# A change to a kernel

A Trainium2 kernel in Tile. Each change is traced through the code before it is run; then its result is given, and at the end why.

## The reference

~~~python
import numpy as np
def setup_inputs():
    batch, n_heads, seq, head_dim = 8, 12, 1024, 64
    return {
        "attn_weights": np.random.randn(batch, n_heads, seq, seq).astype(np.float32),
        "v": np.random.randn(batch, n_heads, seq, head_dim).astype(np.float32),
    }
def reference(attn_weights: np.ndarray, v: np.ndarray) -> np.ndarray:
    return np.einsum('bhqs,bhsd->bhqd', attn_weights, v).astype(np.float32)
import numpy as _np_drawn
_drawn = setup_inputs
def setup_inputs():
    _np_drawn.random.seed(5946337)
    return _drawn()
~~~

## The kernel

This version passes the check below.

~~~python
from contextlib import ExitStack
import concourse.bass as bass
import concourse.tile as tile
from concourse import bass_utils, mybir
from concourse.bass import ds, ts
from concourse._compat import with_exitstack
@with_exitstack
def kernel_body(
    ctx: ExitStack,
    tc: tile.TileContext,
    attn_weights: bass.AP,
    v: bass.AP,
    out: bass.AP,
):
    nc = tc.nc
    fp32 = mybir.dt.float32
    bf16 = mybir.dt.bfloat16
    PE, DVE, ACT = (getattr(mybir.EngineType, x) for x in ("PE", "DVE", "Activation"))
    B, H, Q, S = attn_weights.shape
    D = v.shape[-1]
    NH = B * H
    P = 128
    VH = 4
    VP = P // VH
    G = Q // VP // 2
    GH = G // 2
    HP = P // 2
    KW = S // (2 * P)
    SB = S // P
    VB = S // VP // SB
    NV = NH // VH
    NU = 2 * NV
    HELD_FROM = NV - 8
    BY_SYNC = NV - 4
    RING = 5
    NO = 2 * RING
    HALVED = NU - 2
    def slot(q):
        return q % NO
    attn_q = attn_weights.rearrange("b (hq four) (p r) s -> (b hq) (four p) (r s)", four=VH, p=VP)
    out_q = out.rearrange("b (hq four) (p r) d -> (b hq) (four p) (r d)", four=VH, p=VP)
    out_2 = out.rearrange("b h q d -> (b h) q d").rearrange(
        "(hq two four) (p r) d -> hq (four p) two (r d)", two=2, four=VH, p=VP
    )
    v_2 = v.rearrange("b h q d -> (b h) q d").rearrange(
        "(hq two four) (p r) d -> hq (four p) two (r d)", two=2, four=VH, p=VP
    )
    def on_dve(g):
        return g % 8 in (0, 2, 4, 5, 7)
    def count_of(g):
        return sum(on_dve(x) == on_dve(g) for x in range(g + 1))
    PER_DVE = sum(on_dve(g) for g in range(G))
    PER_ACT = G - PER_DVE
    with tc.tile_critical(no_gpsimd_drain=True):
        sem = tc.alloc_semaphore
        sb = lambda name, shape, dt: nc.alloc_sbuf_tensor(name, shape, dt).ap()
        ident = sb("ident", [P, P], fp32)
        spread = sb("spread", [P, VB, P], bf16)
        abf = [sb(f"abf{i}", [P, G, S], bf16) for i in range(2)]
        at = sb("at", [P, G, KW, P, 2], bf16)
        vr = sb("vr", [P, 2, VB, SB * D], bf16)
        vbf = sb("vbf", [P, SB, VH, D], bf16)
        ot = sb("ot", [P, GH, P], fp32)
        osb = sb("osb", [P, NO, 2 * G, D], fp32)
        v32 = osb[:, ds(NO - 2, 2)].rearrange("p n r d -> p (n r d)")
        bank = [nc.alloc_psum_tensor(f"bank{i}", [P, 512], fp32).ap() for i in range(8)]
        pt = [b.rearrange("p (k j) -> p k j", k=KW) for b in bank[:4]]
        po = bank[4:6]
        px = bank[6:8]
        s_abf = [sem(f"s_abf{i}") for i in range(2)]
        s_second = {n: sem(f"s_second{n}") for n in range(HALVED, NU)}
        s_v0, s_v = sem("s_v0"), sem("s_v")
        s_osb = [sem(f"s_osb{i}") for i in range(2)]
        s_held, s_end = sem("s_held"), sem("s_end")
        s_t = {True: sem("s_t_dve"), False: sem("s_t_act")}
        s_sp = [sem("s_sp_dve"), sem("s_sp_act")]
        s_m = [sem("s_m_dve"), sem("s_m_act")]
        s_back = sem("s_back")
        s_cp = [sem(f"s_cp{g}") for g in range(G - 4)]
        s_last = [sem("s_last_dve"), sem("s_last_act")]
        s_ot = [sem(f"s_ot{h}") for h in range(2)]
        s_vbf = [sem(f"s_vbf{h}") for h in range(2)]
        s_out, s_fin = sem("s_out"), [sem("s_fin0"), sem("s_fin1")]
        s_memset, s_const, s_vr = sem("s_memset"), sem("s_const"), sem("s_vr")
        s_half, s_free = sem("s_half"), sem("s_free")
        pe = nc.tensor
        def transpose_g(a, g, n):
            if g >= 4:
                pe.wait_ge(s_cp[g - 4], n)
            words = a[:, g].bitcast(fp32).rearrange("p (c k) -> p k c", k=KW)
            for k in range(KW):
                last = pe.matmul(
                    out=pt[g % 4][:, k],
                    lhsT=words[:, k],
                    rhs=ident,
                    is_transpose=True,
                    start=(k == 0),
                    stop=(k == KW - 1),
                )
            last.then_inc(s_t[on_dve(g)])
        def spread_v(two, banks):
            for h, ps in enumerate(banks):
                rows = ds(h * VP, VP)
                for b in range(VB):
                    last = pe.matmul(
                        out=ps,
                        lhsT=spread[rows, b],
                        rhs=vr[rows, two, b],
                        start=(b == 0),
                        stop=(b == VB - 1),
                    )
                last.then_inc(s_sp[h % 2])
        def transpose_back(parts=((0, 4, px[0]), (4, 4, px[1]))):
            for j0, jn, ps in parts:
                for j in range(jn):
                    last = pe.matmul(
                        out=ps[:, ds(j * P, P)],
                        lhsT=ot[:, j0 + j],
                        rhs=ident,
                        is_transpose=True,
                        start=(j == 0),
                        stop=(j == jn - 1),
                    )
                last.then_inc(s_back)
        def multiply(outs, h, half):
            n = 0
            for kw in range(KW):
                for par in range(2):
                    last = pe.matmul(
                        out=outs,
                        lhsT=vbf[:, 2 * kw + par, h],
                        rhs=at[:, ds(half * GH, GH), kw, ds(h * VP, VP), par],
                        start=(n == 0),
                        stop=(n == SB - 1),
                    )
                    n += 1
            return last
        def wait_both(s, n):
            for x in s:
                pe.wait_ge(x, n)
        def pe_unit(i, n, loaded, it):
            pe.wait_ge(*loaded)
            for g in range(G):
                if g == GH:
                    pe.wait_ge(s_half, n)
                transpose_g(abf[i], g, n)
            wait_both(s_ot, n)
            if i == 0:
                pe.wait_ge(s_vr, it)
                odd = pe.snap((it - 1) % 2)
                with pe.If(odd > 0):
                    spread_v(1, po + px)
                with pe.Else():
                    spread_v(0, po + px)
                wait_both(s_vbf, it * 2)
            transpose_back()
            wait_both(s_last, n)
            for hp in range(2):
                for h in range(2):
                    for half in range(2):
                        outs = po[hp][ds(half * D, D), ds(h * GH * VP, GH * VP)]
                        last = multiply(outs, 2 * hp + h, half)
                last.then_inc(s_m[hp])
        pe.wait_ge(s_const, 1 + VH)
        with nc.Fori(1, NV + 1, 1, engines=(PE,)) as it:
            loaded = pe.snap(it * 16)
            second = pe.snap(it * 2)
            first = pe.snap(second - 1)
            pe_unit(0, first, (s_abf[0], loaded), it)
            pe_unit(1, second, (s_abf[1], loaded), it)
        wait_both(s_ot, NU + 1)
        transpose_back()
        def engine(dve):
            eng = nc.vector if dve else nc.scalar
            copy = nc.vector.tensor_copy if dve else nc.scalar.copy
            per = PER_DVE if dve else PER_ACT
            e = 0 if dve else 1
            def spread_copy(h, ps, count):
                eng.wait_ge(s_sp[e], count)
                copy(
                    out=vbf[:, :, h], in_=ps.rearrange("p (k d) -> p k d", k=SB)
                ).then_inc(s_vbf[e])
            def back_copy(rows, j0, jn, ps, count):
                eng.wait_ge(s_back, count)
                return copy(
                    out=rows.rearrange("p (half j) d -> p j half d", half=2)[:, ds(j0, jn)],
                    in_=ps[:, ds(0, jn * P)].rearrange("p (j half d) -> p j half d", half=2, d=D),
                )
            def back_copies(rows, count, free=None):
                if free is not None:
                    eng.wait_ge(s_free, free)
                for k in range(2):
                    last = back_copy(rows, 4 * k, 4, px[k], count + k + 1)
                last.then_inc(s_out)
            def copy_g(g, count):
                eng.wait_ge(s_t[dve], count)
                ins = copy(
                    out=at[:, g].rearrange("c k j two -> c (k j two)"),
                    in_=bank[g % 4].bitcast(bf16),
                )
                if g < G - 4:
                    ins.then_inc(s_cp[g])
                elif g == (G - 1 if dve else G - 2):
                    ins.then_inc(s_last[e])
            def product(count):
                eng.wait_ge(s_m[e], count)
                copy(
                    out=ot.rearrange("c j (h p) -> c h j p", h=VH)[:, ds(2 * e, 2)],
                    in_=po[e].rearrange("c (h j p) -> c h j p", h=2, j=GH),
                ).then_inc(s_ot[e])
            mine = [g for g in range(G) if on_dve(g) == dve]
            def unit(n, base, rows, free):
                of_t, of_sp, of_back, of_m = base
                for g in mine:
                    copy_g(g, of_t + (n * per + count_of(g)))
                if n % 2 == 0:
                    spread_copy(e, po[e], of_sp + (n + 1))
                    spread_copy(2 + e, px[e], of_sp + (n + 2))
                if not dve:
                    back_copies(rows, of_back + 2 * n, free)
                product(of_m + (n + 1))
            un = 2 if dve else 4
            with nc.Fori(1, 2 * NV // un + 1, 1, engines=(DVE if dve else ACT,)) as it:
                base = [eng.snap(it * (un * k) - un * k) for k in (per, 1, 2, 1)]
                if not dve:
                    free = eng.snap(it + 0)
                    this = eng.snap((it - 1) % RING * 2)
                    last = eng.snap((it + (RING - 2)) % RING * 2)
                for n in range(un):
                    rows = None
                    if not dve:
                        at_slot = last + 1 if n == 0 else this + (n - 1) // 2
                        rows = osb[:, ds(at_slot, 1), ds((n - 1) % 2 * G, G)].rearrange(
                            "p one r d -> p (one r) d"
                        )
                    unit(n, base, rows, free if n == 1 and not dve else None)
            k = 1 - e
            rows = osb[:, slot(NV - 1), ds(G, G)]
            back_copy(rows, 4 * k, 4, px[k], 2 * NU + k + 1).then_inc(s_fin[k])
        nc.vector.memset(ident, 0.0).then_inc(s_memset)
        nc.vector.memset(spread, 0.0).then_inc(s_memset)
        for h in range(2):
            nc.vector.memset(ot[:, :, ds(h * HP, HP)], 0.0).then_inc(s_ot[h])
        nc.vector.wait_ge(s_v0, 16 * 4)
        nc.vector.tensor_copy(out=vr.rearrange("p two b x -> p (two b x)"), in_=v32).then_inc(s_vr, 2)
        engine(True)
        engine(False)
        pool = nc.gpsimd
        def load_attn(n):
            pieces = [(0, G)] if n < HALVED else [(0, GH), (GH, GH)]
            for g0, gn in pieces:
                pool.dma_start(
                    out=abf[n % 2][:, ds(g0, gn)].rearrange("p g s -> p (g s)"),
                    in_=attn_q[n // 2][:, ds((n % 2 * G + g0) * S, gn * S)],
                ).then_inc(s_abf[n % 2] if g0 == 0 else s_second[n], 16)
        def load_v(iv):
            pool.dma_start(
                out=vr.rearrange("p two b x -> p two (b x)"), in_=v_2[iv]
            ).then_inc(s_v, 16)
        def store(q, fours, eng, done):
            eng.wait_ge(s_out, 2 * (q + fours) + 1)
            at_slot = osb[:, ds(slot(q), fours)].rearrange("p n r d -> p n (r d)")
            eng.dma_start(
                out=out_2[q // 2] if fours == 2 else out_q[q],
                in_=at_slot if fours == 2 else at_slot[:, 0],
                **({"single_packet": True} if eng is pool else {}),
            ).then_inc(done, 16)
        def store_2(q):
            store(q, 2, pool, s_osb[q // 2 % 2] if q < HELD_FROM else s_held)
        load_attn(0)
        load_attn(1)
        pool.wait_ge(s_memset, 2)
        pool.affine_select(
            out=ident,
            in_=ident,
            compare_op=mybir.AluOpType.not_equal,
            fill=1.0,
            base=0,
            pattern=[[-1, P]],
            channel_multiplier=1,
        ).then_inc(s_const)
        for h in range(VH):
            pool.wait_ge(s_const, h + 1)
            pool.affine_select(
                out=spread[ds(h * VP, VP)],
                in_=spread[ds(h * VP, VP)],
                compare_op=mybir.AluOpType.not_equal,
                fill=1.0,
                base=0,
                pattern=[[1, VB], [-1, P]],
                channel_multiplier=VB,
            ).then_inc(s_const)
        for n in range(NU - 2):
            q, i = n // 2, n % 2
            if i == 0 and q % 2 == 1 and q + 1 < NV:
                for s in s_sp:
                    pool.wait_ge(s, 2 * q + 2)
                load_v((q + 1) // 2)
            pool.wait_ge(s_t[True], (n + 1) * PER_DVE)
            load_attn(n + 2)
            if i == 0 and q % 2 == 0 and 0 < q <= HELD_FROM:
                store_2(q - 2)
        for q in range(HELD_FROM, BY_SYNC, 2):
            store_2(q)
        pool.drain()
        v32_2 = v32.rearrange("p (two x) -> p two x", two=2)
        for two, p0, pn in ((0, 0, P), (1, 0, 96), (1, 96, 22), (1, 118, 10)):
            nc.sync.dma_start(
                out=v32_2[ds(p0, pn), two], in_=v_2[0][ds(p0, pn), two]
            ).then_inc(s_v0, 16)
        nc.sync.sem_inc(s_free, RING)
        for n in range(-2, NU - 2):
            if n + 2 < HALVED:
                nc.sync.wait_ge(s_abf[n % 2], 16 * ((n + 2) // 2 + 1))
            else:
                nc.sync.wait_ge(s_second[n + 2], 16)
            nc.sync.sem_inc(s_half)
            if n >= 0 and n % 2 == 0:
                q = n // 2
                if q % 2 == 1 and q + 1 < NV:
                    nc.sync.wait_ge(s_v, 16 * ((q + 1) // 2))
                    nc.sync.sem_inc(s_vr, 2)
                if q % 2 == 1 and 1 < q <= HELD_FROM:
                    nc.sync.wait_ge(s_osb[(q - 3) // 2 % 2], 16 * ((q - 3) // 4 + 1))
                    nc.sync.sem_inc(s_free)
        store(NV - 4, 2, nc.sync, s_end)
        store(NV - 2, 1, nc.sync, s_end)
        rows = osb[:, slot(NV - 1)].rearrange("p (u half j) d -> p u half j d", u=2, half=2)
        outs = out_q[NV - 1].rearrange("p (u half j d) -> p u half j d", u=2, half=2, j=GH)
        nc.sync.wait_ge(s_out, NU)
        nc.sync.dma_start(out=outs[:, 0], in_=rows[:, 0]).then_inc(s_end, 16)
        for k in range(2):
            nc.sync.wait_ge(s_fin[k], 1)
            js = ds(4 * k, 4)
            nc.sync.dma_start(out=outs[:, 1, :, js], in_=rows[:, 1, :, js]).then_inc(s_end, 16)
        for k in range(2):
            nc.sync.wait_ge(s_osb[k], 16 * (HELD_FROM // 4))
        nc.sync.wait_ge(s_held, 16 * (BY_SYNC - HELD_FROM) // 2)
        nc.sync.wait_ge(s_end, 16 * 5)
_INS = ['attn_weights', 'v']
_OUTS = [((8, 12, 1024, 64), 'float32')]
def kernel(**inputs):
    import numpy as _np
    import concourse.bacc as _bacc
    import concourse.tile as _tile
    from concourse import mybir as _mybir
    from concourse.bass_utils import run_bass_kernel_spmd as _run
    nc = _bacc.Bacc("TRN2", target_bir_lowering=False, num_devices=1)
    arrays, args = {}, []
    for name in _INS:
        a = _np.ascontiguousarray(inputs[name])
        if a.dtype.kind in "iu":
            a = a.astype(_np.int64)
        arrays[f"in_{name}_dram"] = a
        args.append(nc.dram_tensor(f"in_{name}_dram", a.shape, _mybir.dt.from_np(a.dtype), kind="ExternalInput").ap())
    for i, (shape, dtype) in enumerate(_OUTS):
        dt = _mybir.dt.from_np(_np.dtype(dtype))
        args.append(nc.dram_tensor(f"out_{i}_dram", shape, dt, kind="ExternalOutput").ap())
    with _tile.TileContext(nc) as tc:
        kernel_body(tc, *args)
    r = _run(nc, [arrays], core_ids=[0])
    got = tuple(r.results[0][f"out_{i}_dram"] for i in range(len(_OUTS)))
    return got[0]
~~~

## The check

Each version is built for the chip and then run in the instruction-level simulator with its race detector on. The run must end, and the outputs must be finite and agree with the reference within bounds. A version can fail by a data race, a semaphore race, a deadlock, NaN or inf, wrong values, a read of memory that it has not written, or a refusal by the build. The simulator fills memory that was never written with NaN and refuses most reads of bytes that still belong to an earlier tile. Tile gives a tile its slot at its first write; tiles of one tag take their slots in the order in which the code first writes them, while other ready work may be reordered; a deadlock over slots is found when the kernel is built. The race detector takes semaphore waits and drains, with what follows from them, as order. Queue order serves between TensorE's matmuls and transposes, except in the row-tile case below; on another engine it does not order a compute instruction's write after an earlier compute instruction's read, whatever the distance. It also counts as data races, when nothing orders them, two engines on one PSUM bank and 32-partition quadrant, reads included; two matmuls from different row tiles of one tiling mode into one bank and quadrant; and two Pool instructions in which different Q7 cores both read or both write the same 16 partitions, the cores being counted from each operand's start partition. A wait on an engine's compute instruction covers its earlier compute instructions. Most reads of SBUF or PSUM bytes last written under another tensor's name are refused, padding included.

## Change 1, to the kernel above

~~~diff
--- before.py
+++ after.py
@@ -70,7 +70,7 @@
         s_abf = [sem(f"s_abf{i}") for i in range(2)]
         s_second = {n: sem(f"s_second{n}") for n in range(HALVED, NU)}
         s_v0, s_v = sem("s_v0"), sem("s_v")
-        s_osb = [sem(f"s_osb{i}") for i in range(2)]
+        s_osb = sem("s_osb")
         s_held, s_end = sem("s_held"), sem("s_end")
         s_t = {True: sem("s_t_dve"), False: sem("s_t_act")}
         s_sp = [sem("s_sp_dve"), sem("s_sp_act")]
@@ -246,6 +246,11 @@
         engine(True)
         engine(False)
         pool = nc.gpsimd
+        def load_attn_of(hq, i):
+            pool.dma_start(
+                out=abf[i].rearrange("p g s -> p (g s)"),
+                in_=attn_q[ds(hq, 1), :, ds(i * G * S, G * S)].rearrange("one p x -> (one p) x"),
+            ).then_inc(s_abf[i], 16)
         def load_attn(n):
             pieces = [(0, G)] if n < HALVED else [(0, GH), (GH, GH)]
             for g0, gn in pieces:
@@ -255,7 +260,8 @@
                 ).then_inc(s_abf[n % 2] if g0 == 0 else s_second[n], 16)
         def load_v(iv):
             pool.dma_start(
-                out=vr.rearrange("p two b x -> p two (b x)"), in_=v_2[iv]
+                out=vr.rearrange("p two b x -> p two (b x)"),
+                in_=v_2[ds(iv, 1)].rearrange("one p two x -> (one p) two x"),
             ).then_inc(s_v, 16)
         def store(q, fours, eng, done):
             eng.wait_ge(s_out, 2 * (q + fours) + 1)
@@ -265,8 +271,6 @@
                 in_=at_slot if fours == 2 else at_slot[:, 0],
                 **({"single_packet": True} if eng is pool else {}),
             ).then_inc(done, 16)
-        def store_2(q):
-            store(q, 2, pool, s_osb[q // 2 % 2] if q < HELD_FROM else s_held)
         load_attn(0)
         load_attn(1)
         pool.wait_ge(s_memset, 2)
@@ -290,18 +294,34 @@
                 pattern=[[1, VB], [-1, P]],
                 channel_multiplier=VB,
             ).then_inc(s_const)
-        for n in range(NU - 2):
-            q, i = n // 2, n % 2
-            if i == 0 and q % 2 == 1 and q + 1 < NV:
-                for s in s_sp:
-                    pool.wait_ge(s, 2 * q + 2)
-                load_v((q + 1) // 2)
+        def pool_eight(t, slot_at, four, three, stored):
+            for n in range(4):
+                if n == 2:
+                    for x in s_sp:
+                        pool.wait_ge(x, four + 4)
+                    load_v(t + 1)
+                pool.wait_ge(s_t[True], three + (n + 1) * PER_DVE)
+                load_attn_of(2 * t + (n + 2) // 2, n % 2)
+                if n == 0 and slot_at is not None:
+                    pool.wait_ge(s_out, four + 1)
+                    pool.wait_ge(s_osb, stored)
+                    pool.dma_start(
+                        out=out_2[ds(t - 1, 1)].rearrange("one p two x -> (one p) two x"),
+                        in_=osb[:, ds(slot_at, 2)].rearrange("p n r d -> p n (r d)"),
+                        single_packet=True,
+                    ).then_inc(s_osb, 16)
+        pool_eight(0, None, 0, 0, None)
+        with nc.Fori(1, HELD_FROM // 2 + 1, 1, engines=(mybir.EngineType.Pool,)) as it:
+            slot_at = pool.snap((it - 1) % RING * 2)
+            four, three = (pool.snap(it * (4 * x)) for x in (1, PER_DVE))
+            pool_eight(it, slot_at, four, three, pool.snap(it * 16 - 16))
+        for t in range(HELD_FROM // 2 + 1, NV // 2 - 1):
+            pool_eight(t, None, 4 * t, 4 * t * PER_DVE, None)
+        for n in range(NU - 4, NU - 2):
             pool.wait_ge(s_t[True], (n + 1) * PER_DVE)
             load_attn(n + 2)
-            if i == 0 and q % 2 == 0 and 0 < q <= HELD_FROM:
-                store_2(q - 2)
         for q in range(HELD_FROM, BY_SYNC, 2):
-            store_2(q)
+            store(q, 2, pool, s_held)
         pool.drain()
         v32_2 = v32.rearrange("p (two x) -> p two x", two=2)
         for two, p0, pn in ((0, 0, P), (1, 0, 96), (1, 96, 22), (1, 118, 10)):
@@ -309,20 +329,26 @@
                 out=v32_2[ds(p0, pn), two], in_=v_2[0][ds(p0, pn), two]
             ).then_inc(s_v0, 16)
         nc.sync.sem_inc(s_free, RING)
-        for n in range(-2, NU - 2):
-            if n + 2 < HALVED:
-                nc.sync.wait_ge(s_abf[n % 2], 16 * ((n + 2) // 2 + 1))
-            else:
-                nc.sync.wait_ge(s_second[n + 2], 16)
-            nc.sync.sem_inc(s_half)
-            if n >= 0 and n % 2 == 0:
-                q = n // 2
-                if q % 2 == 1 and q + 1 < NV:
-                    nc.sync.wait_ge(s_v, 16 * ((q + 1) // 2))
-                    nc.sync.sem_inc(s_vr, 2)
-                if q % 2 == 1 and 1 < q <= HELD_FROM:
-                    nc.sync.wait_ge(s_osb[(q - 3) // 2 % 2], 16 * ((q - 3) // 4 + 1))
-                    nc.sync.sem_inc(s_free)
+        def relay(to, of, n, by=1):
+            nc.sync.wait_ge(of, n)
+            nc.sync.sem_inc(to, by)
+        def relays_of(four, eight, stored):
+            for n in range(4):
+                relay(s_half, s_abf[n % 2], four + 16 * (2 + n // 2))
+                if n == 2:
+                    relay(s_vr, s_v, eight + 16, 2)
+                    if stored is not None:
+                        relay(s_free, *stored)
+        for i in range(2):
+            relay(s_half, s_abf[i], 16)
+        relays_of(0, 0, None)
+        with nc.Fori(1, HELD_FROM // 2, 1, engines=(mybir.EngineType.SP,)) as it:
+            four, eight = (nc.sync.snap(it * x) for x in (32, 16))
+            relays_of(four, eight, (s_osb, eight))
+        for t in range(HELD_FROM // 2, NV // 2 - 1):
+            relays_of(32 * t, 16 * t, None)
+        for n in range(HALVED, NU):
+            relay(s_half, s_second[n], 16)
         store(NV - 4, 2, nc.sync, s_end)
         store(NV - 2, 1, nc.sync, s_end)
         rows = osb[:, slot(NV - 1)].rearrange("p (u half j) d -> p u half j d", u=2, half=2)
@@ -333,8 +359,7 @@
             nc.sync.wait_ge(s_fin[k], 1)
             js = ds(4 * k, 4)
             nc.sync.dma_start(out=outs[:, 1, :, js], in_=rows[:, 1, :, js]).then_inc(s_end, 16)
-        for k in range(2):
-            nc.sync.wait_ge(s_osb[k], 16 * (HELD_FROM // 4))
+        nc.sync.wait_ge(s_osb, 16 * (HELD_FROM // 2))
         nc.sync.wait_ge(s_held, 16 * (BY_SYNC - HELD_FROM) // 2)
         nc.sync.wait_ge(s_end, 16 * 5)
 _INS = ['attn_weights', 'v']
~~~

### Trace

1. The diff in order.
   - `s_osb` becomes one semaphore instead of two.
   - `load_attn_of(hq, i)` is new: it loads `abf[i]` from `attn_q` at an index that may be in a register.
   - `load_v` slices `v_2` with `ds(iv, 1)`.
   - `store_2` is removed.
   - The Pool loop over n becomes `pool_eight`: t = 0, a register loop, static trips, and two last loads. It touches `s_sp`, `s_t[True]`, `s_out`, `s_osb`, `s_abf`, `s_v`, `s_second`, `osb`, `abf` and `vr`.
   - The held stores call `store(..., s_held)`.
   - The SP loop becomes `relay`/`relays_of` with a register loop. It touches `s_half`, `s_vr`, `s_free`, `s_abf`, `s_second`, `s_v` and `s_osb`.
   - The final wait on `s_osb` is merged.

2. Constants: NH = 96, NV = 24, NU = 48, HELD_FROM = 16, BY_SYNC = 20, RING = 5, NO = 10, HALVED = 46, G = 16. `on_dve` takes five of each eight groups, so PER_DVE = 10.

3. Coverage of Pool units. The old loop ran n = 0..45. `pool_eight(t)` covers 4t..4t+3. t = 0 gives 0..3, the loop `Fori(1, 9)` gives t = 1..8 (4..35), and `range(9, 11)` gives 36..43. `range(44, 46)` finishes with `load_attn(46)` and `load_attn(47)`, both halved. The last load by `load_attn_of` is unit 45, below HALVED, so no unit that needs `s_second` is loaded whole.

4. Indices of the loads. Absolute unit 4t+n+2 has q = 2t+(n+2)//2 and buffer n%2, exactly `load_attn_of(2 * t + (n + 2) // 2, n % 2)`. At t = 8, n = 3 this is q = 18, i = 1, unit 37, the successor of unit 35 by two. The free range is i*16384 for 16384 of 32768 elements. In the merge `(one p)`, only a size-1 axis is folded into the partitions, which were already one dimension in `attn_q`. The shape is [128, 16384], as in `abf[i]`.

5. Does a load overwrite `abf` while PE still reads it? The wait is `three + (n + 1) * PER_DVE`, with three = 40t. At t = 5, n = 1 it is 220 = (21+1)*10, for unit 21. Group 15 has 15 % 8 = 7, a DVE group, so the last count of a unit comes from its last transpose group on PE. A wait on an engine's compute instruction covers its earlier compute instructions. The reads of that buffer are finished.

6. V loads. The old condition fell at q = 2t+1 with wait 2q+2 = 4t+4 and index t+1. The new lines give `four + 4` and `load_v(t + 1)`, at n == 2 and before the attention load, in the old place. The last is t = 10, index 11, of 12 entries. Both `s_sp` counters cover the PE reads of `vr` for that pair, so the write is ordered after them.

7. Stores. Trip t writes `out_2[t-1]` from slots (t-1)%5*2 and the next. t = 1 uses slots 0, 1; t = 5 uses 8, 9; t = 6 uses 0, 1; t = 8 uses 4, 5. `slot(2(t-1))` gives the same. The wait `four + 1` equals 2(q+2)+1 for q = 2(t-1): t = 1 gives 5, t = 8 gives 33. Eight stores cover q = 0..14; `s_held` takes q = 16 and 18. SP then stores 20, 22 and 23.

8. Can the single `s_osb` be met by the wrong store? The Trainium skill's DMA page warns that two DMAs in flight on one semaphore can fill a count early. Here `pool.wait_ge(s_osb, stored)` precedes each store with stored = 16(t-1): 0 at t = 1, 16 at t = 2, 112 at t = 8. A store is therefore issued only when all earlier ones are complete, and never two are in flight. A value of 16k can come only from the first k stores. Removing the alternating semaphores is paid for by that wait.

9. Does that extra wait stall Pool for ever? The previous store DMA was already issued and waits on nothing, so it lands. The `s_out` wait at t needs ACT's unit 4t, whose attention was loaded at Pool unit 4t-2, before the wait. ACT's trip t+1 reaches unit 4t before its own `s_free` wait (taken at n == 1), and needs only `s_free` >= t from trip t. SP supplies 5 at once. For t = 8, ACT needs 8 = 5+3, so stores 1..3, done on Pool before t = 8. No cycle.

10. SP relays. The old wait for unit 4t+n+2 was 16*((4t+n+2)//2+1) = 32t+16*(2+n//2), which is `four + 16 * (2 + n // 2)` with four = 32t. The two initial relays wait for 16. t = 0, then `Fori(1, 8)` gives t = 1..7, then 8..10, then `s_second[46]` and `[47]`. Increments of `s_half`: 2+44+2 = 48 = NU.
    `s_vr` follows `s_v` >= 16t+16: 16 at t = 0, 176 at t = 10, eleven V loads in all.

11. `s_free`. The old trips were q = 3..15, t = 1..7, waiting for t stores in sum. The new wait is `(s_osb, eight)` with eight = 16t. The total is 5+7 = 12, and ACT's twelve trips wait up to 12. ACT trip 6 reuses slots 0, 1 after `s_free` 6, which follows store 1 of those slots. The order between that DMA's read and ACT's write goes through SP. Within a trip SP keeps the order half, vr, free.

12. Could SP's order block it? At t, n = 2, SP waits for store t. Store t is issued by Pool at unit 4t, before the load of unit 4t+4 that SP has just awaited, so the store needs nothing later from SP except `s_half`, already given for units up to 4t+4. Closed.

13. Legality of register operands. `it`, `snap`, products and `% RING` are used on PE and ACT already. The new kind is a register offset on DMA operands in DRAM and in SBUF; the Trainium skill's DMA page gives the DGE table an entry for the SBUF base, which fits a computed SBUF address. The cast load stays on Pool, where that page places casts. The store keeps its 128-partition shape. Dimension 0 remains the partition for `osb`, and only the slot dimension moves, at most 8 plus 2 of 10.

14. End. `s_osb` >= 128 equals eight stores times 16. `s_held` >= 32 is two stores. `s_end` >= 80 is five DMAs. All outputs are awaited.

15. The weighing. Every wait value, index and trip count equals the unrolled one. The riskiest new access is the register-addressed store from `osb` on a single semaphore, closed by `pool.wait_ge(s_osb, stored)`. What remains is a builder objection to a register form in a DMA, which no line shows. The forecast is a pass.

Verdict before the run: it passes the check (chance of passing: 88 in 100).

### Result

The version passed the check.

## Why change 1 passed

A near version failed with a data race:

~~~text
RaceCondition: Single-core race (core 0)
READ(abf0) without proper synchronization with prior op WRITE(abf0) that updates s_second46 to 16, but this READ only waited on s_second46 >= 0. The prior op is SDMA packets on SWDGE queue 0 (qPoolDynamic) engines 0,1,2,3,4,5,6,7,8,9,10,11,12,13,14,15 (#66 on engine 0).
Prior Instruction I-815 :  PL DMACopy out=[dt.bfloat16@abf0_set+8192:[[16384, 128], [1, 8192]]] in=[dt.float32@in_attn_weights_dram_set+96477184:[[32768, 128], [1, 8192]]] queue=qPoolDynamic mode=Copy oob_is_err=True cce_op=AluOpType.bypass single_packet=False ant_dge_precooked=False  update:S[s_second46]+=16
[cut]
~~~

From that version to this one (the hunks that bear on the fault; 4 others are left out):

~~~diff
--- before.py
+++ after.py
@@ -344,16 +343,11 @@
             relay(s_half, s_abf[i], 16)
         relays_of(0, 0, None)
-        PAIRED = (HELD_FROM // 2 - 1) // 2
-        with nc.Fori(1, PAIRED + 1, 1, engines=(mybir.EngineType.SP,)) as it:
-            stored = nc.sync.snap(it * 16)
-            for k in range(2):
-                four, eight = (nc.sync.snap(it * (2 * x) - (1 - k) * x) for x in (32, 16))
-                relays_of(four, eight, (s_osb[k], stored))
-        for t in range(2 * PAIRED + 1, NV // 2 - 1):
-            relays_of(
-                32 * t, 16 * t, (s_osb[0], 16 * (t // 2 + 1)) if t < HELD_FROM // 2 else None
-            )
-        for n in range(HALVED - 2, NU):
-            relay(s_half, *((s_abf[n % 2], 16 * (n // 2 + 1)) if n < HALVED else (s_second[n], 16)))
+        with nc.Fori(1, HELD_FROM // 2, 1, engines=(mybir.EngineType.SP,)) as it:
+            four, eight = (nc.sync.snap(it * x) for x in (32, 16))
+            relays_of(four, eight, (s_osb, eight))
+        for t in range(HELD_FROM // 2, NV // 2 - 1):
+            relays_of(32 * t, 16 * t, None)
+        for n in range(HALVED, NU):
+            relay(s_half, s_second[n], 16)
         store(NV - 4, 2, nc.sync, s_end)
         store(NV - 2, 1, nc.sync, s_end)
~~~

The easiest place to break was the tally of `s_half`. PE's `pe_unit` waits `pe.wait_ge(s_half, n)` with n = 1..48, once per unit, before its groups from `GH` on. SP must therefore bring `s_half` to 47 only after the load of unit 46 and to 48 only after that of unit 47; here it raises it exactly once per unit, each time after that unit's load.

In this version SP raises it 2 times at the start, 44 times in `relays_of` for t = 0..10 (units 2..45), then for `range(HALVED, NU)`, units 46 and 47: 48 in all.

The near version ended with `for n in range(HALVED - 2, NU)`. Its `relays_of` also ran t = 0..10 (0, then 1..6, then 7..10), so units 44 and 45 were relayed twice, 50 increments in all. Both waits were already met, so `s_half` could reach 48 with no wait on `s_second`. PE's unit 46 needs only 47. The message matches: a read of `abf0` that waited on `s_second46 >= 0`, against the load at `abf0_set+8192`, the second half of unit 46.

The rule comes from the code and the message: the order holds only if the count reached implies that unit's wait. Here the 47th and 48th increments follow `s_second[46]` and `s_second[47]`.

On a chip. No chip run of this version is shown, and a pass in the simulator leaves that open.

The trace in hindsight. The forecast was right. Step 10 decided it: it recounts 2+44+2 = 48 and names the waits on `s_second[46]` and `s_second[47]`, the very tally that the near version had as 50. One clause is too wide: step 15 says that every wait value equals the unrolled one, but the `s_osb` values differ (SP's wait for store t is 16t on one semaphore, where it was 16*((t-1)//2+1) on one of two), and Pool's wait on `s_osb` is new, as step 8 itself says. Steps 8 and 9 rightly close the merged `s_osb`; a version without `pool.wait_ge(s_osb, stored)` is not run. The result settles step 15's open doubt: the builder took the register-addressed DMA operands. Step 13's link from the DGE table entry to a register slot was an inference, which the pass supports only for the build and the simulator.

To carry over. When an unrolled loop that forwards one semaphore to another is split into a first trip, a register loop, static trips and a tail, list the units that each part forwards and check that none is forwarded twice, because an early surplus increment meets a later unit's wait before its load has landed.
